# A change to a kernel

A Trainium2 kernel in raw Bass. Each change is traced through the code before it is run; then its result is given, and at the end why.

## The inputs

From the reference program:

~~~python
D_MODEL = 1024
BATCH = 1
SEQ = 1024
DEPTH = 1
MEM_LEN = 256
N_MLSTM_HEADS = 4
MLSTM_HEAD_DIM = 128
MLSTM_WIDTH = N_MLSTM_HEADS * MLSTM_HEAD_DIM
CONV_WIDTH = 4
MLSTM_CHUNK = 128
N_DIFF_HEADS = 4
DIFF_QK_DIM = 64
DIFF_V_DIM = 2 * DIFF_QK_DIM
DIFF_WIDTH = N_DIFF_HEADS * DIFF_V_DIM
Q_BLOCK = 128
N_MEM_HEADS = 4
MEM_HEAD_DIM = 128
MEM_WIDTH = N_MEM_HEADS * MEM_HEAD_DIM
MIX_WIDTH = MLSTM_WIDTH + DIFF_WIDTH + MEM_WIDTH
IN_WIDTHS = (MLSTM_WIDTH, MLSTM_WIDTH, MLSTM_WIDTH,
             2 * N_DIFF_HEADS * DIFF_QK_DIM, 2 * N_DIFF_HEADS * DIFF_QK_DIM, DIFF_WIDTH, DIFF_WIDTH,
             MEM_WIDTH, MEM_WIDTH)
IN_WIDTH = 4608
NORM_EPS = 1e-6
_first_inputs = first_inputs
_narrow_inputs = first_inputs
CHUNK = 64
LEFT_CHUNKS = 8
BAND = (LEFT_CHUNKS + 1) * CHUNK
ATT_HEADS = 8
ATT_HEAD_DIM = 64
ATT_WIDTH = ATT_HEADS * ATT_HEAD_DIM
MAX_REL_DIST = 128
SGU_CHUNK = 128
SGU_GROUPS = 4
SGU_WIDTH = 512
SGU_GROUP_DIM = SGU_WIDTH // SGU_GROUPS
def setup_inputs(seed=0):
    out = dict(first_inputs(seed))
    for name, value in second_inputs(seed + 1).items():
        if name != "x":
            out[name + "_2"] = value
    for name, value in third_inputs(seed + 2).items():
        if name != "x":
            out[name + "_3"] = value
    return out
def setup_inputs(seed=0):
    import zlib
    import numpy as np
    out = dict(_drawn_inputs(seed))
    spreads = {}
    factors = {}
    for name, (base, spread) in spreads.items():
        noise = np.random.default_rng([zlib.crc32(name.encode()), seed]).standard_normal(out[name].shape)
        drawn = base * np.exp(spread * noise) if base else spread * noise
        out[name] = __import__('jax').numpy.asarray(drawn.astype(out[name].dtype))
    for name, factor in factors.items():
        out[name] = (out[name] * factor).astype(out[name].dtype)
    return out
~~~

## The kernel

This version passes the check below. Parts that the changes do not touch are left out, as marked.

~~~python
import math
from contextlib import ExitStack
import concourse.bass as bass
from concourse import mybir
from concourse.alu_op_type import AluOpType as ALU
F32 = mybir.dt.float32
F32R = mybir.dt.float32r
ACT = mybir.ActivationFunctionType
AX = mybir.AxisListType.X
P = 128
D = 1024
KB = D // P
# ... lines 13 to 17 left out
TILES = 16
# ... lines 19 to 29 left out
META = 16
LW = T + META
# ... lines 32 to 89 left out
    at = 0
# ... lines 91 to 101 left out
class Line:
    def __init__(self, eng, sem):
        self.eng, self.sem, self.n = eng, sem, 0
# ... lines 105 to 108 left out
    def wait(self, n=None):
        self.eng.wait_ge(self.sem, self.n if n is None else n)
def wait(eng, sem, n):
    if isinstance(n, int) and n <= 0:
        return
    eng.wait_ge(sem, n)
# ... lines 115 to 117 left out
def build(nc, xT, memT, stream, params, wqkv, sgu, bias2, lru_w, metaT, outT, o_scr, h_scr, blocks=(1, 2, 3)):
    TL, WH = plan(blocks)
    NSLOT = len(TL) // TILES
    with ExitStack() as ctx:
# ... lines 122 to 130 left out
        def L(name, n):
            return S(name), LATER[name][1] + n
        def wait_later(eng, name, n):
            if n > 0:
                eng.wait_ge(*L(name, n))
        def S(name):
            if name in LATER:
                name = LATER[name][0]
            if name not in sems:
                sems[name] = ctx.enter_context(nc.semaphore(name))
            return sems[name]
        base = -(-nc.sbuf_base // 32) * 32
        def at(name, offset, shape, dt=F32):
            return nc.alloc_sbuf_tensor_at(name, shape, dt, offset=base + offset)
        ps = ctx.enter_context(nc.psum_tensor("ps", [P, 8 * BANK], F32))
        RAW = at("raw", 0, [P, 2, TILES, P])
# ... lines 147 to 149 left out
        XHI = at("xhi", X, [P, KB, T], F32R)
        XLO = at("xlo", X + 32768, [P, KB, T], F32R)
        C = X + 66560
        PAR = at("par", C, [P, NPARAM])
        A = C + 8512
# ... lines 155 to 162 left out
        NCOL = small("norm_columns", [P, KB])
# ... lines 164 to 166 left out
        def half(quad, ob):
            c = QUAD * (quad % 2) + 2 * BANK * ob
            return ps[:, c:c + 2 * BANK]
        def free(quad):
            return S(f"quad_free{quad % 2}")
        def freed(quad, ob, loop=None):
# ... lines 173 to 179 stand in the diff
                     diag=at(f"{name}_diag", scr + 12 * n, [P, n]))
            applied = nb if gain else 0
# ... lines 182 to 188 stand in the diff
                norm_counts[step] += k
            return N
        def of(N, step, n):
            return S("norm_" + step), N["before"][step] + n
        def norm_square(act, N, b):
            if b >= 2:
                act.wait_ge(*of(N, "add", b - 1))
            dst = N["acc"][:, :] if b == 0 else N["sq"][:, b % 2, :]
            nc.scalar.activation(dst, N["src"](b), ACT.Square).then_inc(S("norm_sq"), 1)
        def norm_add(dve, N, b):
            if b == 0:
                return
            dve.wait_ge(*of(N, "sq", b + 1))
            if b >= 2:
                dve.wait_ge(*of(N, "add", b - 1))
            nc.vector.tensor_tensor(N["acc"][:, :], N["acc"][:, :], N["sq"][:, b % 2, :], ALU.add)\
# ... lines 205 to 207 left out
        def norm_sum(pe, N):
            norm_columns(pe, N)
            norm_spread(pe, N)
        def norm_columns(pe, N):
            pe.wait_ge(*of(N, "add", N["nb"] - 1))
            for j, w in norm_tiles(N):
                mm = nc.tensor.matmul(ps[0:w, N["bank"] + j:N["bank"] + j + 1], N["acc"][:, P * j:P * j + w],
                                      par("ones", 0, 1), start=True, stop=True)
            mm.then_inc(S("norm_sum"), 1)
        def norm_spread(pe, N):
            pe.wait_ge(*of(N, "diag", 1))
            for c in range(0, N["n"], HALF):
                w, rows = min(HALF, N["n"] - c), min(P, N["n"])
                mm = nc.tensor.matmul(ps[:, N["bank"] + c:N["bank"] + c + w], ONES[0:rows, :], N["diag"][0:rows, c:c + w],
                                      start=True, stop=True)
            mm.then_inc(S("norm_inv"), 1)
        def norm_root(act, N):
            act.wait_ge(*of(N, "sum", 1))
            tiles, rows = len(norm_tiles(N)), min(P, N["n"])
            nc.scalar.activation(NCOL[0:rows, 0:tiles], ps[0:rows, N["bank"]:N["bank"] + tiles], ACT.Sqrt, bias=EPSC[0:rows, :],
                                 scale=1.0 / (N["nb"] * P)).then_inc(S("norm_root"), 1)
        def raw_high(act, N, b):
            nc.scalar.activation(N["hi"](b), N["src"](b), ACT.Copy, scale=N["gain"](b)).then_inc(S("norm_hi"), 1)
        def raw_low(dve, N, b):
            dve.wait_ge(*of(N, "hi", b + 1))
            nc.vector.scalar_tensor_tensor(N["lo"](b), N["src"](b), N["gain"](b), N["hi"](b).bitcast(F32),
                                           ALU.mult, ALU.subtract).then_inc(S("norm_lo"), 1)
        def norm_keep(act, N):
            act.wait_ge(*of(N, "inv", 1))
            nc.scalar.activation(N["kept"][:, :], ps[:, N["bank"]:N["bank"] + N["n"]], ACT.Copy).then_inc(S("norm_kept"), 1)
        def norm_diag(dve, N):
            tiles, rows = len(norm_tiles(N)), min(P, N["n"])
            dve.wait_ge(*of(N, "root", 1))
            nc.vector.reciprocal(NCOL[0:rows, 0:tiles], NCOL[0:rows, 0:tiles]).then_inc(S("norm_recip"), 1)
            dve.wait_ge(*of(N, "recip", 1))
            nc.vector.tensor_tensor(N["diag"][0:rows, :].rearrange("p (j t) -> p j t", j=tiles),
# ... lines 244 to 246 left out
        def norm_inv(dve, N):
            norm_diag(dve, N)
            dve.wait_ge(*of(N, "inv", 1))
            return ps[:, N["bank"]:N["bank"] + N["n"]]
        def norm_apply(dve, N, following=None):
            inv = norm_inv(dve, N)
            for b in range(N["nb"] + 1):
                if b < N["nb"]:
                    dst = N["out"](b) if N["out"] else N["sq"][:, b % 2, :]
                    if not N["out"] and b >= 2:
                        dve.wait_ge(*of(N, "lo", b - 1))
                    nc.vector.scalar_tensor_tensor(dst, N["src"](b), N["gain"](b), inv, ALU.mult, ALU.mult)\
# ... lines 259 to 261 left out
                if b >= 1 and not N["out"]:
                    dve.wait_ge(*of(N, "hi", b))
                    nc.vector.tensor_tensor(N["lo"](b - 1), N["sq"][:, (b - 1) % 2, :], N["hi"](b - 1).bitcast(F32),
                                            ALU.subtract).then_inc(S("norm_lo"), 1)
        def norm_again(dve, N, first, end):
# ... lines 267 to 288 stand in the diff
                nc.scalar.activation(N["hi"](b), N["sq"][:, b % 2, :], ACT.Copy).then_inc(S("norm_hi"), 1)
        def slot_start(pe, slot, loop):
            pe.wait_ge(split_done, up(slot + 1, loop))
        def quad_start(pe, quad, loop=None):
            n = 2 * (quad // 2)
# ... lines 294 to 302 stand in the diff
                q = quad + o // o_per_quad
                if o % o_per_quad == 0:
                    quad_start(pe, q, qloop)
                c0 = QUAD * (q % 2) + 2 * BANK * (o % o_per_quad)
                for n, k in enumerate(ks):
                    if before and (o, n) in before:
                        before[o, n]()
                    s, r = slot + t // TILES, (slot + t // TILES) % 2
                    first = t % TILES == 0
                    if first:
# ... lines 313 to 320 stand in the diff
                            mm = nc.tensor.matmul(ps[:, c0 + c:c0 + c + width], w, x(k, a, width),
                                                  start=(n == 0 and m == 0), stop=(n == len(ks) - 1 and m == 2))
# ... lines 323 to 330 stand in the diff
                if o % o_per_quad == o_per_quad - 1:
                    mm.then_inc(quad_ready, 1)
        def down_tiles(pe, where, n, ready, sloop, qloop):
            slot, quad = where
            order = [(o, k) for o in range(4) for k in range(n - 1)] + [(o, n - 1) for o in range(4)]
            order += [(o, k) for o in range(4, 8) for k in range(n)]
            for o, k in order:
                q = quad + o // 2
                if k == 0 and o % 2 == 0:
                    quad_start(pe, q, qloop)
# ... lines 341 to 343 left out
                first = t % TILES == 0
                if first:
                    slot_start(pe, s, sloop)
                if o == 0:
                    pe.wait_ge(*ready(k))
                w_hi, w_lo = WHI[:, r, t % TILES, :], WLO[:, r, t % TILES, :]
                for m, (w, x) in enumerate(((w_hi, hhi), (w_hi, hlo), (w_lo, hhi))):
                    for a, c in ((0, 0), (HALF, BANK)):
                        mm = nc.tensor.matmul(ps[:, c0 + c:c0 + c + HALF], w, x(k, a, HALF),
                                              start=(k == 0 and m == 0), stop=(k == n - 1 and m == 2))
                        if first:
                            mm.then_inc(slot_used, 1)
                        first = False
                if k == n - 1 and o % 2 == 1:
                    mm.then_inc(quad_ready, 1)
        def token_tiles(pe, where, xhi, xlo, nt=NT):
            slot, quad = where
            for i in range(2):
# ... lines 362 to 364 left out
                first = s > 0
                for tt in range(nt):
# ... lines 367 to 370 left out
                    for kk in range(4):
# ... lines 372 to 374 left out
                        for m, (x, w) in enumerate(((xhi, w_hi), (xhi, w_lo), (xlo, w_hi))):
# ... lines 376 to 379 left out
                            first = False
                    if i == 1 and (tt % 4 == 3 or tt == nt - 1):
                        mm.then_inc(quad_ready, 1)
# ... lines 383 to 400 left out
        def _(pool):
            def split(r, loads, done, used):
                pool.wait_ge(raw_loaded[r], loads)
                if used is not None:
                    pool.wait_ge(slot_used, used)
# ... lines 406 to 423 left out
        if 1 in blocks:
            XS = at("x_in", A, [P, KB, T])
            NRM1 = norm_set("n1", lambda b: XS[:, b, :], T, lambda b: par("norm_g", b), A + 32768, WH["x_m"][1],
                            hi=lambda b: XHI[:, b, :], lo=lambda b: XLO[:, b, :])
            PR = at("pre", A, [P, 12, T])
            XCV = PR[:, 0:4, :]
            QT = at("q_t", A + 16384, [P, H1, T])
            KT = at("k_t", A + 32768, [P, H1, T])
# ... lines 432 to 471 left out
            MXH = at("mem_hi", A + 57344, [P, KB, MEM], F32R)
            MXL = at("mem_lo", A + 65536, [P, KB, MEM], F32R)
            MS = at("mem_in", A + 73728, [P, KB, MEM])
            NRMM = norm_set("nm", lambda b: MS[:, b, :], MEM, lambda b: par("mem_norm_g", b), A + 81920, WH["mem_k"][1],
                            hi=lambda b: MXH[:, b, :], lo=lambda b: MXL[:, b, :])
# ... lines 477 to 503 left out
        def pe_block1(pe):
# ... lines 505 to 511 left out
            for n in range(13):
# ... lines 513 to 523 left out
                if n >= 1:
                    m = n - 1
                    src = KT[:, m % 2, :] if m < 4 else (QT if m < 8 else KT)[:, m % 4, :]
# ... lines 527 to 591 left out
            last = WH["v_d"][1] + 1
# ... lines 593 to 642 left out
            last = WH["q_c"][1] + 1
# ... lines 644 to 673 left out
        def act_block1(act):
# ... lines 675 to 744 left out
            for name, dst, scale in (("q_d", QT, -SCD), ("k_d", KD, 1.0)):
                q0 = WH[name][1]
                for b in range(4):
                    q = q0 + b // 2
                    act.wait_ge(quad_ready, q + 1)
                    nc.scalar.activation(dst[:, b, :], half(q, b % 2), ACT.Copy, scale=scale).then_inc(free(q), 1)
            q0 = WH["v_d"][1]
            for s in range(2):
                act.wait_ge(quad_ready, q0 + s + 1)
                for ob in range(2):
                    nc.scalar.activation(VD[:, 4 * s + 2 * ob:4 * s + 2 * ob + 2, :],
                                         half(q0 + s, ob).rearrange("p (t c) -> p t c", t=2), ACT.Copy).then_inc(free(q0 + s), 1)
# ... lines 757 to 759 left out
            for i in range(n_steps + 3):
# ... lines 761 to 767 left out
                if 1 <= i <= n_steps:
# ... lines 769 to 772 left out
                    nc.scalar.activation(PTD[s % 2][:, 0:n], ps[:, 4 * BANK:4 * BANK + n], ACT.Copy).then_inc(S("d_ptk"), 1)
# ... lines 774 to 793 left out
            for b in range(4):
                q = q0 + b // 2
                act.wait_ge(quad_ready, q + 1)
                nc.scalar.activation(KM[:, b, :], half(q, b % 2)[:, 0:MEM], ACT.Copy).then_inc(free(q), 1)
            q0 = WH["mem_v"][1]
            act.wait_ge(quad_ready, q0 + 1)
            nc.scalar.activation(VM[:, :, :], half(q0, 0).rearrange("p (t c) -> p t c", t=2), ACT.Copy).then_inc(free(q0), 2)
            q0 = WH["q_c"][1]
            for b in range(4):
                q = q0 + b // 2
                act.wait_ge(quad_ready, q + 1)
                nc.scalar.activation(QC[:, b, :], half(q, b % 2), ACT.Copy).then_inc(free(q), 1)
            for j in range(NT + 2):
                if j >= 2:
                    act.wait_ge(S("c_pt"), j - 1)
                    wait(act, S("c_o"), j - 2)
                    nc.scalar.activation(PTC[:, :], ps[:, 4 * BANK:6 * BANK], ACT.Copy).then_inc(S("c_ptk"), 1)
# ... lines 811 to 819 left out
            for zb in range(13):
                if zb < 12:
                    q = q0 + zb // 2
                    act.wait_ge(quad_ready, q + 1)
                    wait(act, S("y_done"), zb)
                    nc.scalar.activation(SIL[:, :], half(q, zb % 2), ACT.Silu).then_inc(free(q), 1)
                if 1 <= zb <= 8:
                    act.wait_ge(S("y_done"), zb)
                    nc.scalar.activation(YH[:, zb - 1, :], PR[:, zb - 1, :], ACT.Copy).then_inc(S("y_hi"), 1)
# ... lines 829 to 831 left out
            for zb in range(8, 12):
                act.wait_ge(S("y_done"), zb + 1)
                nc.scalar.activation(YHC[:, zb - 8, :], PR[:, zb, :], ACT.Copy).then_inc(S("y_hi"), 1)
# ... lines 835 to 839 left out
        def dve_block1(dve):
# ... lines 841 to 845 left out
            dve.wait_ge(quad_ready, WH["x_m"][1] + 1)
# ... lines 847 to 1025 left out
            for zb in range(13):
# ... lines 1027 to 1030 left out
                if 1 <= zb <= 8:
                    dve.wait_ge(S("y_hi"), zb)
                    dve.wait_ge(S("y_done"), zb)
                    nc_v.tensor_tensor(YL[:, zb - 1, :], PR[:, zb - 1, :], YH[:, zb - 1, :].bitcast(F32), ALU.subtract)\
                        .then_inc(S("y_lo"), 1)
            for zb in range(8, 12):
                dve.wait_ge(S("y_hi"), zb + 1)
                nc_v.tensor_tensor(YL[:, zb, :], PR[:, zb, :], YHC[:, zb - 8, :].bitcast(F32), ALU.subtract)\
                    .then_inc(S("y_lo"), 1)
            for b in range(KB):
                q = WH["out_1"][1] + b // 2
                dve.wait_ge(quad_ready, q + 1)
                dve.wait_ge(S(f"x_again{b // 2}"), 16)
                nc_v.tensor_tensor(HX[:, b, :], HX[:, b, :], half(q, b % 2), ALU.add).then_inc(free(q), 1)
                if b >= 1:
                    norm_add(dve, NRMF, b - 1)
            norm_add(dve, NRMF, KB - 1)
            norm_apply(dve, NRMF, NRM2 if 2 in blocks else None)
        HH = at("hidden_hi", A + 49152, [P, 4, T], F32R)
        HL = at("hidden_lo", A + 65536, [P, 4, T], F32R)
        FA = at("ff_act", A + 32768, [P, 2, T])
# ... lines 1052 to 1070 stand in the diff
                eng.wait_ge(S("f3_x"), up(blocks_before + j + 1, loop and (loop[0], 4)))
        def act_group(act, k, n, up_quad, blocks_before, loop, N=None):
# ... lines 1073 to 1108 stand in the diff
                made(dve, k, j, up_quad, blocks_before, loop, first)
                dve.wait_ge(S(k + "_hi"), up(blocks_before + j + 1, bl))
                nc.vector.tensor_tensor(HL[:, j, :], FT[:, j % 2, :], HH[:, j, :].bitcast(F32), ALU.subtract)\
# ... lines 1112 to 1117 stand in the diff
                    norm_add(dve, N, b - 1)
            if N:
                norm_add(dve, N, KB - 1)
        def layer(k):
            b, ff = (2, FF2) if k == "f2" else (3, FF3)
            slots, quads = (6, 8) if k == "f2" else (4, 8)
            return lambda g: (WH[f"up_{b}_{g}"], WH[f"down_{b}_{g}"]), ff // 4, ff % 4, slots, quads
# ... lines 1125 to 1130 stand in the diff
                pe_group(pe, k, rest, *at_group(full), 4 * full, None)
# ... lines 1132 to 1137 stand in the diff
                act_group(act, k, rest, at_group(full)[0][1], 4 * full, None)
        def dve_groups(dve, k, stream_tile, first, N):
            at_group, full, rest, slots, quads = layer(k)
            up_q, down_q = at_group(0)[0][1], at_group(0)[1][1]
            last = full if rest else full - 1
            dve_group(dve, k, 4, up_q, down_q, 0, None, stream_tile, first=first)
            with dve.Fori(1, last) as i:
                dve_group(dve, k, 4, up_q, down_q, 0, (i, slots, quads), stream_tile)
            dve_group(dve, k, rest or 4, at_group(last)[0][1], at_group(last)[1][1], 4 * last, None, stream_tile, N)
        if 2 in blocks:
            NRM2 = norm_set("n2", lambda b: H[:, b, :], T, lambda b: par("norm_mix_2", b), A + 32768, WH["q_2"][1],
                            hi=lambda b: XHI[:, b, :], lo=lambda b: XLO[:, b, :])
# ... lines 1150 to 1173 left out
            NRMG = norm_set("n2g", lambda b: H2[:, b, :], T, lambda b: par("norm_ffn_2", b), A + 32768, WH["up_2_0"][1],
                            hi=lambda b: XHI[:, b, :], lo=lambda b: XLO[:, b, :], spread_at=A + 81920)
# ... lines 1176 to 1184 left out
        def pe_block2(pe):
# ... lines 1186 to 1189 left out
            last = WH["v_2"][1] + 1
# ... lines 1191 to 1233 left out
            for pair in range(2):
                feature_tiles(pe, WH[f"gate_0{pair}"], 4, range(KB), xhi, xlo)
                feature_tiles(pe, WH[f"branch_0{pair}"], 4, range(4), ahi, alo,
                              ready=(lambda n: (S("att_lo"), n + 1)) if pair == 0 else None)
            token_tiles(pe, WH["vs_2"], xhi, xlo)
            feature_tiles(pe, WH["u_2"], 4, range(KB), xhi, xlo)
            last = WH["u_2"][1] + 1
# ... lines 1241 to 1250 left out
            for pair in range(2):
                feature_tiles(pe, WH[f"gate_1{pair}"], 4, range(KB), xhi, xlo)
                feature_tiles(pe, WH[f"branch_1{pair}"], 4, range(4), shi, slo,
                              ready=(lambda n: (S("sgu_lo_done"), n + 1)) if pair == 0 else None)
            feature_tiles(pe, WH["out_2"], 8, range(KB), xhi, xlo, ready=lambda n: (S("mg_lo"), n + 1), last=S("mg_used"))
            pe_groups(pe, "f2", NRMG)
            norm_sum(pe, NRMO)
        def act_block2(act):
# ... lines 1259 to 1263 left out
            for b in range(KB):
                if 1 in blocks:
                    act.wait_ge(*of(NRMF, "x", b + 1))
# ... lines 1267 to 1272 left out
            nc.scalar.activation(BIAS[:, :, :], BIAS[:, :, :], ACT.Copy, scale=-1.0).then_inc(S("bias_turned"), 1)
            act.wait_ge(S("h_spilled"), 16)
            for name, dst, scale in (("q_2", Q2, -(64.0 ** -0.5)), ("k_2", K2, 1.0)):
                q0 = WH[name][1]
                for b in range(4):
                    q = q0 + b // 2
                    act.wait_ge(quad_ready, q + 1)
                    nc.scalar.activation(dst[:, b, :], half(q, b % 2), ACT.Copy, scale=scale).then_inc(free(q), 1)
            q0 = WH["v_2"][1]
            for s in range(2):
                act.wait_ge(quad_ready, q0 + s + 1)
                for ob in range(2):
                    nc.scalar.activation(V2[:, 4 * s + 2 * ob:4 * s + 2 * ob + 2, :],
                                         half(q0 + s, ob).rearrange("p (t c) -> p t c", t=2), ACT.Copy).then_inc(free(q0 + s), 1)
            n_steps = len(STEPS2)
            for i in range(n_steps + 2):
                if i >= 2:
# ... lines 1290 to 1293 left out
                    nc.scalar.activation(PT2[:, s % 3, 0:n], ps[:, 4 * BANK:4 * BANK + n], ACT.Copy).then_inc(S("a_ptk"), 1)
# ... lines 1295 to 1301 left out
            for b in range(4):
                nc.scalar.activation(ATH[:, b, :], AT[:, b, :], ACT.Copy).then_inc(S("att_hi_done"), 1)
            def gates(branch, pair):
                q0 = WH[f"gate_{branch}{pair}"][1]
                for b in range(4):
                    q = q0 + b // 2
                    act.wait_ge(quad_ready, q + 1)
                    if pair:
                        before = WH[f"branch_{branch}0"][1] + b // 2
                        act.wait_ge(free(before), freed(before, b % 2))
# ... lines 1312 to 1321 left out
            for s in range(2):
                act.wait_ge(quad_ready, q0 + s + 1)
                for ob in range(2):
                    nc.scalar.activation(VS[:, 4 * s + 2 * ob:4 * s + 2 * ob + 2, :],
                                         half(q0 + s, ob).rearrange("p (t c) -> p t c", t=2), ACT.Gelu_apprx_tanh)\
# ... lines 1327 to 1330 left out
            for b in range(4):
                q = q0 + b // 2
                act.wait_ge(quad_ready, q + 1)
                nc.scalar.activation(U2[:, b, :], half(q, b % 2), ACT.Gelu_apprx_tanh).then_inc(free(q), 1)
            for g in range(4):
# ... lines 1336 to 1338 left out
                nc.scalar.activation(SH[:, g, :], U2[:, g, :], ACT.Copy).then_inc(S("sgu_hi_done"), 1)
# ... lines 1340 to 1344 left out
            for b in range(KB):
                act.wait_ge(S("merged"), b + 1)
                nc.scalar.activation(XHI[:, b, :], MG[:, b, :], ACT.Copy).then_inc(S("mg_hi"), 1)
            def out_square(b):
                q = WH["out_2"][1] + b // 2
                act.wait_ge(free(q), freed(q, b % 2))
                norm_square(act, NRMG, b)
            def out_high(b):
                if b < KB - 1:
                    act.wait_ge(*L("mg_used", b + 1))
                raw_high(act, NRMG, b)
            for b in range(6):
                out_square(b)
            for b in range(6):
                out_high(b)
            for b in range(6, KB):
                out_square(b)
# ... lines 1362 to 1369 stand in the diff
                q = q0 + b // 2
                act.wait_ge(free(q), freed(q, b % 2))
                norm_square(act, NRMO, b)
            norm_root(act, NRMO)
        def dve_block2(dve):
# ... lines 1375 to 1408 left out
            def merge(branch, pair):
                for b in range(4):
                    q, o = WH[f"branch_{branch}{pair}"][1] + b // 2, 4 * pair + b
                    gate = WH[f"gate_{branch}{pair}"][1] + b // 2
                    dve.wait_ge(quad_ready, q + 1)
                    dve.wait_ge(free(gate), freed(gate, b % 2))
                    if branch == 0:
                        nc.vector.tensor_tensor(MG[:, o, :], SG[:, b, :], half(q, b % 2), ALU.mult).then_inc(free(q), 1)
                    else:
                        wait(dve, S("merged"), o)
                        nc.vector.tensor_tensor(TMG[:, :], SG[:, b, :], half(q, b % 2), ALU.mult).then_inc(free(q), 1)
# ... lines 1420 to 1435 left out
            for tt in range(NT):
                x = VS[:, tt, :]
                nc.vector.tensor_scalar(x, x, MV2[:, tt, 0:1], MV2[:, tt, 1:2], ALU.subtract, ALU.mult).then_inc(S("vn"), 1)
# ... lines 1439 to 1453 left out
            for g in range(4):
                dve.wait_ge(S("sgu_hi_done"), g + 1)
                nc.vector.tensor_tensor(SL[:, g, :], U2[:, g, :], SH[:, g, :].bitcast(F32), ALU.subtract)\
# ... lines 1457 to 1459 left out
            for b in range(KB):
                dve.wait_ge(S("mg_hi"), b + 1)
                nc.vector.tensor_tensor(XLO[:, b, :], MG[:, b, :], XHI[:, b, :].bitcast(F32), ALU.subtract).then_inc(S("mg_lo"), 1)
            dve.wait_ge(S("h2_loaded"), 16)
            for b in range(KB):
                q = WH["out_2"][1] + b // 2
                dve.wait_ge(quad_ready, q + 1)
                nc.vector.tensor_tensor(H2[:, b, :], H2[:, b, :], half(q, b % 2), ALU.add).then_inc(free(q), 1)
                if 1 <= b < 6:
                    norm_add(dve, NRMG, b - 1)
                if b == 5:
                    norm_add(dve, NRMG, 5)
                    for i in range(6):
                        raw_low(dve, NRMG, i)
            norm_add(dve, NRMG, KB - 2)
            raw_low(dve, NRMG, KB - 2)
            norm_add(dve, NRMG, KB - 1)
# ... lines 1477 to 1485 stand in the diff
            H2I = H2 if 2 in blocks else at("h2", A, [P, KB, T])
            MT = at("meta", A + 49152, [P, KB, META])
            XH3 = at("xhi3", X, [P, KB, LW], F32R)
            XL3 = at("xlo3", X + 33280, [P, KB, LW], F32R)
            FIRST3 = WH[PAIRS3[0][0]][1]
            NRM3M = norm_set("n3m", lambda b: MT[:, b, :], META, lambda b: par("norm_mix_g_3", b), A + 49664, FIRST3,
                             hi=lambda b: XH3[:, b, 0:META], lo=lambda b: XL3[:, b, 0:META])
            NRM3 = norm_set("n3", lambda b: H2I[:, b, :], T, lambda b: par("norm_mix_g_3", b), A + 32768, FIRST3,
                            hi=lambda b: XH3[:, b, META:LW], lo=lambda b: XL3[:, b, META:LW])
# ... lines 1495 to 1521 left out
            NRMP = norm_set("n3p", lambda b: H3[:, b, :], T, lambda b: par("norm_mlp_g_3", b), A + 54336, WH["up_3_0"][1],
                            hi=lambda b: XHI[:, b, :], lo=lambda b: XLO[:, b, :], bank=2, spread_at=A + 81920)
# ... lines 1524 to 1536 left out
        def pe_out(pe, name, o, ready=None):
# ... lines 1538 to 1545 left out
            for k in range(KB):
                if ready:
                    pe.wait_ge(*ready(k))
# ... lines 1549 to 1555 left out
            mm.then_inc(quad_ready, 1)
# ... lines 1557 to 1564 left out
        def pe_block3(pe):
            norm_sum(pe, NRM3M)
            norm_sum(pe, NRM3)
            pe.wait_ge(*of(NRM3M, "lo", KB))
# ... lines 1569 to 1589 left out
            last = QUAD3["l", 3]
# ... lines 1591 to 1622 left out
            def lru_half(o, between=None):
                c0 = MINE + 2 * BANK * (o % 2)
                wait_later(pe, "lh_kept", o - 1)
                for k in range(4):
# ... lines 1627 to 1630 left out
                    first = t % TILES == 0
# ... lines 1632 to 1636 left out
                    for m, (w, x) in enumerate(((w_hi, xhi), (w_hi, xlo), (w_lo, xhi))):
                        for a in (0, HALF):
# ... lines 1639 to 1642 left out
                            first = False
# ... lines 1644 to 1674 left out
            feature_tiles(pe, WH["out_3b"], 8, range(4, 8), xhi, xlo, ready=lambda n: L("cc_lo", n + 1), last=S("cc_used"),
                          before={(1, 0): rms_sums, (1, 2): rms_columns, (2, 0): rms_spread, (3, 0): lambda: pe.wait_ge(*L("cc_inv_kept", 1))})
            pe_groups(pe, "f3", NRMP)
            norm_sum(pe, NRME)
        def act_block3(act):
# ... lines 1680 to 1684 left out
            else:
                act.wait_ge(*of(NRMO, "sum", 1))
# ... lines 1687 to 1693 left out
            for b in range(KB):
                if 2 in blocks:
                    act.wait_ge(*of(NRMO, "x", b + 1))
# ... lines 1697 to 1706 left out
            def keep(kind, b, dst, pad, func):
                q = QUAD3[kind, b]
                act.wait_ge(quad_ready, q + 1)
# ... lines 1710 to 1721 left out
            def keep_l(b):
                q = QUAD3["l", b]
                act.wait_ge(S("c_gated"), 4)
                act.wait_ge(quad_ready, q + 1)
# ... lines 1726 to 1806 left out
            for b in range(4):
                act.wait_ge(*L("l_scaled", b + 1))
                nc.scalar.activation(XHI[:, b, :], YLW[:, b, META:LW], ACT.Copy).then_inc(S("l_hi"), 1)
            act.wait_ge(*L("l_lo", 4))
            act.dma_start(HL3[1][:, :, :], h_blocks[:, 4:8, :]).then_inc(S("h3_loaded1"), 16)
            def keep_half(o):
                act.wait_ge(*L("lh_ready", o + 1))
                c0 = MINE + 2 * BANK * (o % 2)
                nc.scalar.activation(HL3[o // 4][:, o % 4, :], ps[:, c0:c0 + T], ACT.Copy).then_inc(S("lh_kept"), 1)
# ... lines 1816 to 1828 left out
            for b in range(4):
                act.wait_ge(*L("cc_moved", 2 * (b + 1)))
                nc.scalar.activation(CCO[:, b, :], CCO[:, b, :], ACT.Silu, bias=par("cc_ln_b_3", b),
                                     scale=par("cc_ln_g_3", b)).then_inc(S("cc_silu"), 1)
                act.wait_ge(S("cc_silu"), b + 1)
                nc.scalar.activation(XHI[:, 4 + b, :], CCO[:, b, :], ACT.Copy, scale=par("out_norm_cc_g_3", b))\
# ... lines 1835 to 1843 left out
            nc.scalar.activation(INVC[:, :], ps[:, OTHER + 2 * BANK:OTHER + 2 * BANK + T], ACT.Copy).then_inc(S("cc_inv_kept"), 1)
            def out_square(b):
                act.wait_ge(*L("h3_done", b + 1))
                norm_square(act, NRMP, b)
            def out_high(b):
                if 4 <= b < KB - 1:
                    act.wait_ge(*L("cc_used", b - 3))
                raw_high(act, NRMP, b)
# ... lines 1852 to 1856 left out
            out_high(4)
            out_high(5)
            out_square(6)
            out_square(7)
            out_high(6)
# ... lines 1862 to 1869 stand in the diff
                q = q0 + b // 2
                act.wait_ge(free(q), freed(q, b % 2))
                norm_square(act, NRME, b)
            norm_root(act, NRME)
        def dve_block3(dve):
# ... lines 1875 to 1883 left out
            dve.wait_ge(*of(NRM3, "lo", KB))
# ... lines 1885 to 1895 left out
            def kept(kind, b):
# ... lines 1897 to 2002 left out
            nc.vector.scalar_tensor_tensor(VCOL[:, :], s2, 1.0 / (4 * P), VCOL[:, :], ALU.mult, ALU.subtract).then_inc(S("cc_var"), 1)
# ... lines 2004 to 2013 left out
            def cc_low(b):
                dve.wait_ge(*L("cc_hi", b + 1))
                nc.vector.scalar_tensor_tensor(XLO[:, 4 + b, :], CCO[:, b, :], par("out_norm_cc_g_3", b),
                                               XHI[:, 4 + b, :].bitcast(F32), ALU.mult, ALU.subtract).then_inc(S("cc_lo"), 1)
# ... lines 2018 to 2031 left out
            for b in range(KB):
                q = WH["out_3b"][1] + b // 2
                dve.wait_ge(quad_ready, q + 1)
                nc.vector.tensor_tensor(H3[:, b, :], half(q, b % 2), INVC[:, :], ALU.mult).then_inc(free(q), 1)
                dve.wait_ge(free(q), freed(q, b % 2))
                nc.vector.tensor_tensor(H3[:, b, :], H3[:, b, :], HL3[b // 4][:, b % 4, :], ALU.add).then_inc(S("h3_done"), 1)
                if 1 <= b < 6:
                    norm_add(dve, NRMP, b - 1)
                if 1 <= b < 5:
                    raw_low(dve, NRMP, b - 1)
                if b == 5:
                    norm_add(dve, NRMP, 5)
                    raw_low(dve, NRMP, 4)
                    raw_low(dve, NRMP, 5)
            norm_add(dve, NRMP, KB - 2)
            norm_add(dve, NRMP, KB - 1)
            raw_low(dve, NRMP, KB - 2)
# ... lines 2049 to 2061 stand in the diff
        def _(pe):
            if 1 in blocks:
                pe_block1(pe)
            if 2 in blocks:
                pe_block2(pe)
            if 3 in blocks:
# ... lines 2068 to 2077 left out
        def _(act):
# ... lines 2079 to 2085 left out
            for b in range(KB):
                act.wait_ge(*of(NRME, "x", b + 1))
# ... lines 2088 to 2101 left out
        at, n = PARAMS[name]
# ... lines 2103 to 2147 left out
~~~

## The check

Each version is built for the chip and then run in the instruction-level simulator with its race detector on. The run must end, and the outputs must be finite and agree with the reference within bounds. A version can fail by a data race, a semaphore race, a deadlock, NaN or inf, wrong values, a read of memory that it has not written, or a refusal by the build. The simulator fills memory that was never written with NaN and refuses most reads of bytes that still belong to an earlier tile.

## Change 1, to the kernel above

~~~diff
--- before.py
+++ after.py
@@ -173,7 +173,7 @@
             return up(2 * (quad // 2) + ob + 1, loop)
         quad_ready, split_done, slot_used, hi_done = S("quad_ready"), S("split_done"), S("slot_used"), S("hi_done")
         raw_loaded = [S("raw_loaded0"), S("raw_loaded1")]
-        norm_counts = dict(sq=0, add=0, sum=0, root=0, recip=0, diag=0, inv=0, x=0, hi=0, lo=0, used=0, kept=0)
+        norm_counts = dict(sq=0, add=0, sum=0, root=0, recip=0, diag=0, inv=0, x=0, hi=0, lo=0, kept=0)
         def norm_set(name, src, n, gain, scr, before, nb=KB, hi=None, lo=None, out=None, bank=0, spread_at=None):
             N = dict(bank=QUAD * ((before + 1) % 2) + BANK * bank, src=src, n=n, gain=gain, nb=nb, hi=hi, lo=lo, out=out, before=dict(norm_counts),
                      sq=at(f"{name}_sq", scr, [P, 2, n]), acc=at(f"{name}_acc", scr + 8 * n, [P, n]),
@@ -182,7 +182,7 @@
             cut = (2 * nb if spread_at else nb) if hi else 0
             if spread_at:
                 N["kept"] = at(f"{name}_spread", spread_at, [P, n])
-                norm_counts["used"] += nb - 1
+                N["again"] = at(f"{name}_again", A + 32768, [P, 2, n])
                 norm_counts["kept"] += 1
             for step, k in (("sq", nb), ("add", nb - 1), ("sum", 1), ("root", 1), ("recip", 1), ("diag", 1),
                             ("inv", 1), ("x", applied), ("hi", cut), ("lo", cut)):
@@ -267,22 +267,19 @@
             for b in range(first, end):
                 if b >= 2:
                     dve.wait_ge(*of(N, "lo", KB + b - 1))
-                nc.vector.scalar_tensor_tensor(N["sq"][:, b % 2, :], N["src"](b), N["gain"](b), N["kept"][:, :],
+                nc.vector.scalar_tensor_tensor(N["again"][:, b % 2, :], N["src"](b), N["gain"](b), N["kept"][:, :],
                                                ALU.mult, ALU.mult).then_inc(S("norm_x"), 1)
                 if b >= 1:
                     norm_low_again(dve, N, b - 1)
         def norm_low_again(dve, N, b):
             dve.wait_ge(*of(N, "hi", KB + b + 1))
-            nc.vector.tensor_tensor(N["lo"](b), N["sq"][:, b % 2, :], N["hi"](b).bitcast(F32), ALU.subtract)\
+            nc.vector.tensor_tensor(N["lo"](b), N["again"][:, b % 2, :], N["hi"](b).bitcast(F32), ALU.subtract)\
                 .then_inc(S("norm_lo"), 1)
         def norm_hi_again(act, N, last_raw):
+            act.wait_ge(quad_ready, last_raw + 1)
             for b in range(KB):
                 act.wait_ge(*of(N, "x", b + 1))
-                if b < KB - 1:
-                    act.wait_ge(*of(N, "used", b + 1))
-                else:
-                    act.wait_ge(quad_ready, last_raw + 1)
-                nc.scalar.activation(N["hi"](b), N["sq"][:, b % 2, :], ACT.Copy).then_inc(S("norm_hi"), 1)
+                nc.scalar.activation(N["hi"](b), N["again"][:, b % 2, :], ACT.Copy).then_inc(S("norm_hi"), 1)
         def norm_hi(act, N):
             for b in range(N["nb"]):
                 act.wait_ge(*of(N, "x", b + 1))
@@ -294,9 +291,7 @@
             if loop is not None or n > 0:
                 pe.wait_ge(free(quad), up(n, loop))
         def feature_tiles(pe, where, outs, ks, xhi, xlo, chunks=((0, HALF, 0), (HALF, HALF, BANK)), ready=None,
-                          qloop=None, sloop=None, o_per_quad=2, before=None, raw=None, last=None):
-            if raw:
-                ready = lambda n: of(raw[0], "lo", n + 1)
+                          qloop=None, sloop=None, o_per_quad=2, before=None, last=None):
             slot, quad = where
             t = 0
             for o in range(outs):
@@ -313,8 +308,6 @@
                         slot_start(pe, s, sloop)
                     if ready and o == 0:
                         pe.wait_ge(*ready(n))
-                    if raw and o == raw[1]:
-                        pe.wait_ge(*of(raw[0], "lo", KB + n + 1))
                     w_hi, w_lo = WHI[:, r, t % TILES, :], WLO[:, r, t % TILES, :]
                     for m, (w, x) in enumerate(((w_hi, xhi), (w_hi, xlo), (w_lo, xhi))):
                         for a, width, c in chunks:
@@ -323,8 +316,6 @@
                             if first and (s > 0 or sloop is not None):
                                 mm.then_inc(slot_used, 1)
                             first = False
-                    if raw and o == raw[1] - 1 and n < KB - 1:
-                        mm.then_inc(S("norm_used"), 1)
                     if last and o == outs - 1 and n < len(ks) - 1:
                         mm.then_inc(last, 1)
                     t += 1
@@ -1052,19 +1043,19 @@
         FT = at("ff_tmp", A + 40960, [P, 2, T])
         hhi = lambda k, a, w: HH[:, k, a:a + w]
         hlo = lambda k, a, w: HL[:, k, a:a + w]
-        RAW_OUTS = 2
         def pe_group(pe, k, n, up_where, down_where, blocks_before, loop, N=None):
             sl = loop and (loop[0], loop[1])
             ql = loop and (loop[0], loop[2])
             outs = 2 * n if k == "f2" else n
-            before = N and {(0, 5 if k == "f2" else 6): lambda: norm_columns(pe, N), (1, 2): lambda: norm_spread(pe, N)}
+            before = N and {(0, 7): lambda: norm_columns(pe, N), (1, 2): lambda: norm_spread(pe, N),
+                            (2, 0): lambda: pe.wait_ge(*of(N, "kept", 1))}
             feature_tiles(pe, up_where, outs, range(KB), xhi, xlo, sloop=sl, qloop=ql, o_per_quad=outs // n,
-                          before=before, raw=N and (N, RAW_OUTS))
+                          before=before, ready=N and (lambda m: of(N, "lo", m + 1)))
             bl = loop and (loop[0], n)
             down_tiles(pe, down_where, n, lambda m: (S(k + "_lo"), up(blocks_before + m + 1, bl)), sl, ql)
         def made(eng, k, j, up_quad, blocks_before, loop, N):
-            if k == "f2" and N and j == 0:
-                eng.wait_ge(*L("ff_x", 1))
+            if k == "f2" and N:
+                eng.wait_ge(*L("ff_x", j + 1))
             elif k == "f2":
                 eng.wait_ge(free(up_quad + j), freed(up_quad + j, 1, loop and (loop[0], loop[2])))
             else:
@@ -1073,36 +1064,41 @@
             ql, bl = loop and (loop[0], loop[2]), loop and (loop[0], n)
             for j in range(n):
                 q = up_quad + j
-                if N and k == "f2" and j == 0:
+                if N and k == "f2":
                     act.wait_ge(free(q), freed(q, 0))
-                    nc.scalar.activation(FA[:, 0, :], FA[:, 0, :], ACT.Silu).then_inc(S("ff_raw"), 1)
-                elif not N or k == "f2" or j >= RAW_OUTS:
+                    nc.scalar.activation(FA[:, j % 2, :], FA[:, j % 2, :], ACT.Silu).then_inc(S("ff_raw"), 1)
+                elif not N:
                     act.wait_ge(quad_ready, up(q + 1, ql))
                     nc.scalar.activation(FA[:, j % 2, :], half(q, 0), ACT.Silu if k == "f2" else ACT.Relu)\
                         .then_inc(free(q), 1 if k == "f2" else 2)
                 made(act, k, j, up_quad, blocks_before, loop, N)
                 nc.scalar.activation(HH[:, j, :], FT[:, j % 2, :], ACT.Copy).then_inc(S(k + "_hi"), 1)
+            if N:
+                norm_hi_again(act, N, up_quad + n - 1)
         def relu_raw(dve, N, j, q):
             dve.wait_ge(quad_ready, q + 1)
             nc.vector.scalar_tensor_tensor(FA[:, j % 2, :], half(q, 0), 0.0, N["kept"][:, :], ALU.max, ALU.mult)\
                 .then_inc(free(q), 2)
+        AGAIN = {0: (0, 4), 2: (4, 5), 4: (5, KB)}
         def dve_group(dve, k, n, up_quad, down_quad, blocks_before, loop, stream_tile, N=None, first=None):
             ql, bl = loop and (loop[0], loop[2]), loop and (loop[0], n)
             for j in range(n):
                 q = up_quad + j
                 if j >= 2:
                     dve.wait_ge(S(k + "_lo"), up(blocks_before + j - 1, bl))
-                if k == "f2" and first and j == 0:
+                if k == "f2" and first:
                     dve.wait_ge(quad_ready, q + 1)
-                    nc.vector.tensor_tensor(FA[:, 0, :], half(q, 0), first["kept"][:, :], ALU.mult).then_inc(free(q), 1)
-                    nc.vector.tensor_tensor(FT[:, 0, :], half(q, 1), first["kept"][:, :], ALU.mult).then_inc(free(q), 1)
-                    dve.wait_ge(*L("ff_raw", 1))
+                    nc.vector.tensor_tensor(FA[:, j % 2, :], half(q, 0), first["kept"][:, :], ALU.mult).then_inc(free(q), 1)
+                    nc.vector.tensor_tensor(FT[:, j % 2, :], half(q, 1), first["kept"][:, :], ALU.mult).then_inc(free(q), 1)
+                    dve.wait_ge(*L("ff_raw", j + 1))
                     dve.wait_ge(free(q), freed(q, 1))
-                    nc.vector.tensor_tensor(FT[:, 0, :], FA[:, 0, :], FT[:, 0, :], ALU.mult).then_inc(S("ff_x"), 1)
+                    nc.vector.tensor_tensor(FT[:, j % 2, :], FA[:, j % 2, :], FT[:, j % 2, :], ALU.mult).then_inc(S("ff_x"), 1)
                 elif k == "f2":
                     dve.wait_ge(free(q), freed(q, 0, ql))
                     nc.vector.tensor_tensor(FT[:, j % 2, :], FA[:, j % 2, :], half(q, 1), ALU.mult).then_inc(free(q), 1)
                 else:
+                    if first:
+                        relu_raw(dve, first, j, q)
                     dve.wait_ge(free(q), freed(q, 1, ql))
                     nc.vector.tensor_tensor(FT[:, j % 2, :], FA[:, j % 2, :], FA[:, j % 2, :], ALU.mult)\
                         .then_inc(S(k + "_x"), 1)
@@ -1112,6 +1108,10 @@
                     .then_inc(S(k + "_lo"), 1)
             for b in range(KB):
                 q = down_quad + b // 2
+                if first and b in AGAIN:
+                    norm_again(dve, first, *AGAIN[b])
+                if first and b == 5:
+                    norm_low_again(dve, first, KB - 1)
                 dve.wait_ge(quad_ready, up(q + 1, ql))
                 nc.vector.tensor_tensor(stream_tile[:, b, :], stream_tile[:, b, :], half(q, b % 2), ALU.add).then_inc(free(q), 1)
                 if N and b >= 1:
@@ -1125,6 +1125,7 @@
         def pe_groups(pe, k, N):
             at_group, full, rest, slots, quads = layer(k)
             pe_group(pe, k, 4, *at_group(0), 0, None, N)
+            pe.wait_ge(*of(N, "lo", 2 * KB))
             with pe.Fori(1, full) as i:
                 pe_group(pe, k, 4, *at_group(0), 0, (i, slots, quads))
             if rest:
@@ -1132,6 +1133,7 @@
         def act_groups(act, k, N):
             at_group, full, rest, slots, quads = layer(k)
             act_group(act, k, 4, at_group(0)[0][1], 0, None, N)
+            act.wait_ge(*of(N, "lo", 2 * KB))
             with act.Fori(1, full) as i:
                 act_group(act, k, 4, at_group(0)[0][1], 0, (i, slots, quads))
             if rest:
@@ -1362,8 +1364,6 @@
                 out_high(b)
             norm_root(act, NRMG)
             norm_keep(act, NRMG)
-            norm_hi_again(act, NRMG, WH["up_2_0"][1])
-            act.wait_ge(*of(NRMG, "lo", 2 * KB))
             act_groups(act, "f2", NRMG)
             q0 = WH[f"down_2_{(FF2 - 1) // 4}"][1]
             for b in range(KB):
@@ -1477,9 +1477,6 @@
             raw_low(dve, NRMG, KB - 1)
             norm_diag(dve, NRMG)
             dve.wait_ge(*of(NRMG, "kept", 1))
-            norm_again(dve, NRMG, 0, KB)
-            norm_low_again(dve, NRMG, KB - 1)
-            dve.wait_ge(*of(NRMG, "lo", 2 * KB))
             dve_groups(dve, "f2", H2, NRMG, NRMO)
             norm_apply(dve, NRMO)
         if 3 in blocks:
@@ -1862,8 +1859,6 @@
             out_high(7)
             norm_root(act, NRMP)
             norm_keep(act, NRMP)
-            norm_hi_again(act, NRMP, WH["up_3_0"][1] + RAW_OUTS - 1)
-            act.wait_ge(*of(NRMP, "lo", 2 * KB))
             act_groups(act, "f3", NRMP)
             q0 = WH[f"down_3_{FF3 // 4 - 1}"][1]
             for b in range(KB):
@@ -2049,13 +2044,6 @@
             raw_low(dve, NRMP, KB - 1)
             norm_diag(dve, NRMP)
             dve.wait_ge(*of(NRMP, "kept", 1))
-            up_q = WH["up_3_0"][1]
-            relu_raw(dve, NRMP, 0, up_q)
-            norm_again(dve, NRMP, 0, 5)
-            relu_raw(dve, NRMP, 1, up_q + 1)
-            norm_again(dve, NRMP, 5, KB)
-            norm_low_again(dve, NRMP, KB - 1)
-            dve.wait_ge(*of(NRMP, "lo", 2 * KB))
             dve_groups(dve, "f3", H3, NRMP, NRME)
             norm_apply(dve, NRME)
         @block.tensor
~~~

### Trace

1. Hunks in order.
- `norm_counts` loses `used`, and `norm_set` adds `again` at A+32768, [P,2,n].
- `norm_again`, `norm_low_again` and `norm_hi_again` move from `sq` to `again`. The hi copies now share one `quad_ready` wait, replacing `norm_used`.
- `feature_tiles` loses `raw`, with its `lo` waits and `norm_used` increments.
- `pe_group` calls `norm_columns` at (0,7), `norm_spread` at (1,2) and a `kept` wait at (2,0), with `ready` on `lo`.
- `made`, `act_group` and `dve_group` treat every j of group 0 as raw. `ff_raw` and `ff_x` therefore go from 1 to 4 increments.
- `AGAIN` spreads the renormalisation over the down loop.
- `pe_groups` and `act_groups` wait `lo` 2*KB before the loop. Blocks 2 and 3 lose their pre-group renormalisation.

2. Bytes. T = 1024, so `again` covers A+32768..A+40960, exactly FA. FT covers 40960..49152, HH 49152..65536, HL 65536..81920, and `kept` starts at 81920. For NRMG, `sq` is also FA, `acc` is FT[0], and `diag` (scr+12n = A+45056) is FT[1]. For NRMP, scr is A+54336, so `sq`, `acc` and `diag` lie inside HH and HL. This explains why `again` is separate from `sq`: HH is live during down. Overlaid tensors at fixed offsets are already the kernel's form, and no space is added.

3. Can group 0 overwrite `sq`, `acc` or `diag` too early? DVE waits `kept` before `dve_groups`. `kept` follows `inv` (spread has read diag), which follows diag, root, sum (columns has read acc) and add 7. ACT itself has waited `inv` in `norm_keep` before it writes HH. Both overlays are closed.

4. PSUM. The norm sits in the other quad from up quad q0. In f2 (bank 0), o=0,1 write q0 and o=2 starts q0+1, over the norm banks. The line `(2, 0): lambda: pe.wait_ge(*of(N, "kept", 1))` runs before o=2's first matmul, so ACT's read is over. In f3 the norm has banks 2-3 of the other quad, while o=1 uses banks 0-1 (one output per quad). `norm_spread` in the middle of o=1 has its own banks, and its start flag clears bits only there. The earlier tenant of the norm banks is freed: `norm_columns` waits add 7, hence square 8, which waits `free(q)` or `h3_done`.

5. Does the PE prologue close a cycle? At (0,7) PE waits add 7 and then `lo` 8. DVE issues `norm_add` 7 and `raw_low` 7 without needing `sum`. ACT does `out_high(7)`, then root. At (1,2) PE waits diag, which DVE issues after root. ACT keeps after `inv`. No party waits on a later PE step. The removed `ready = lambda n: of(raw[0], "lo", n + 1)` is restored as `lambda m: of(N, "lo", m + 1)`.

6. Group 0 of f2, j=0. DVE waits q+1, writes FA[0] and FT[0], each adding 1 to `free(q)`. ACT waits `freed(q, 0)`, does Silu, and raises `ff_raw` to 1. DVE waits that and `freed(q, 1)`, which proves both writes complete, multiplies, and raises `ff_x` to 1. ACT then makes HH[0], and DVE makes HL[0]. At j=2 the wait `f2_lo` >= 1 orders reuse of FA[0] and FT[0]: lo 0 came after hi 0 and hi 0 after `ff_x` 1. At j=3 the counts are 4. Could `free` be satisfied by a wrong increment? Both come from DVE in order, and quad q-2 of the same parity contributed its full 2 earlier.

7. f3. `relu_raw` at each j waits q+1, writes FA[j%2], and adds 2 to `free(q)`. The square waits `freed(q, 1)`, so the read follows the write. o=2 needs q0 freed by `relu_raw` 0, which needs `kept`, which needs (1,2), earlier on PE. At j>=2, `f3_lo` j-1 protects FA and FT. ACT skips its relu for every j through `elif not N`, so no quad is freed twice. The factor inv is positive, so max(raw,0)*inv equals relu of the normalised product. In f2, both gate and value are scaled once.

8. XHI overwritten while up matmuls read it? `norm_hi_again(act, N, up_quad + n - 1)` waits quad_ready q0+4. f2 has 8 outputs at 2 per quad and f3 has 4 at 1 per quad, so each makes 4 quads and all up reads are complete. XLO follows through hi.

9. `again` against FA's last users: the final DVE read of FA signals `ff_x` or `f3_x`. ACT's hi waits it, and DVE has waited that hi before lo 3. Only then does `norm_again(0, 4)` write.

10. AGAIN run by hand.
- At b=0: x0, x1, low0, x2 (waits lo KB+1), low1, x3 (lo KB+2), low2.
- At b=2: x4 (waits lo KB+3), low3.
- At b=4: x5, low4, x6, low5, x7, low6. At b=5: low7.
- Eight x, eight hi and eight lo result, matching `norm_counts`.

Does the residual add spoil a source first? H[0..3] are read before add 0, H[4] before add 2, and H[5..7] before add 4. Each low's hi wait follows its x, so completion is proved before add b for 0-3 and 5-7. For H[4], low4 is inside the b=4 call, before add 4. This closes.

11. Down-phase liveness. DVE at b=0 waits on ACT, which needs q0+4 and its own HH copies. PE's down quads need up quads freed, already done by DVE. Quad down+2 needs adds 0 and 1, which precede low4. PE's `lo` 2*KB wait comes after all its down matmuls, so no cycle arises.

12. Removed waits. ACT's `lo` 2*KB wait moves to after group 0 and before the loop's first FA write, so DVE's reads of `again` are over. PE has the same wait before reading normalised XHI and XLO. DVE's own removed wait protected nothing DVE writes in the loop: it does not write `again` or XLO there, and its FT bytes differ.

13. The `LATER` table is left out. Whether another name continues on the semaphore behind `ff_x` or `ff_raw` after a count of 1, or on `norm_used`, cannot be seen. Printed uses show none.

14. Operands are fp32 SBUF or a single PSUM input on DVE, as the Trainium skill's PSUM page requires. `relu_raw` has PSUM in0 and SBUF in1.

15. No printed line breaks. The riskiest access is `again` over FA with in-place residual updates; it is closed by the hi waits in `norm_low_again` and by `act.wait_ge(*of(N, "lo", 2 * KB))`. The remaining doubt is the unseen semaphore offsets. The forecast is a pass.

Verdict before the run: it passes the check (chance of passing: 84 in 100).

### Result

The version passed the check. It also gave the right result on a Trainium2 chip.

## Why change 1 passed

A near version failed with a data race:

~~~text
PsumBankConflict: PSUM bank conflict (core 0): PE WRITE(ps) and the earlier Activation READ(ps) both use PSUM bank 0, partitions 0-31, and nothing orders them: the earlier instruction is Activation instruction #562 and engine PE is only synchronized with Activation instructions through #561.
Prior Instruction I-15974 : ACT Activation wait:S[norm_inv]>=5 out=[dt.float32@n2g_spread_289_set:[[1024, 128], [1, 1024]]] in=[dt.float32@ps_set:[[4096, 128], [1, 1024]], 0, 1, 0] func=ActivationFunctionType.Copy  update:S[norm_kept]++1
[cut]
~~~

From that version to this one:

~~~diff
--- before.py
+++ after.py
@@ -1048,5 +1048,6 @@
             ql = loop and (loop[0], loop[2])
             outs = 2 * n if k == "f2" else n
-            before = N and {(0, 7): lambda: norm_columns(pe, N), (1, 2): lambda: norm_spread(pe, N)}
+            before = N and {(0, 7): lambda: norm_columns(pe, N), (1, 2): lambda: norm_spread(pe, N),
+                            (2, 0): lambda: pe.wait_ge(*of(N, "kept", 1))}
             feature_tiles(pe, up_where, outs, range(KB), xhi, xlo, sloop=sl, qloop=ql, o_per_quad=outs // n,
                           before=before, ready=N and (lambda m: of(N, "lo", m + 1)))
~~~

The weak place is PSUM in f2's group 0. `N["bank"]` puts the norm in the quad opposite `up_quad`, and `norm_keep` makes ACT read T columns there. With two outputs per quad, o=2 opens q0+1, the same quad. Its `quad_start` waits only on `free`, which counts releases by the quad's earlier tenants. `norm_keep` increments `norm_kept` instead, so that wait says nothing about its read.

The line that holds is `(2, 0): lambda: pe.wait_ge(*of(N, "kept", 1))`, which runs before o=2's first matmul. The near version lacks just this entry. Its message names the read: `n2g_spread` out, `ps` in, bank 0, `update:S[norm_kept]++1`, with PE synchronized only through #561 and the read at #562. The PE write is likely o=2's first matmul, since its instruction is cut.

In the kernel before the change, PE waited `of(raw[0], "lo", KB + n + 1)` at o=2. That lo follows an x which DVE issues only after waiting `kept`. Removing `raw` took this order away.

In f3, o=1 and o=3 use banks 0-1 of the norm's quad and the norm has `bank=2`, so that hazard is absent there. The rule, from the Trainium skill's PSUM page and the message: two engines on one bank and quadrant need an order.

The trace in hindsight. Step 4 decided it: it names o=2 opening q0+1 "over the norm banks" and the `kept` wait that runs first, which is the order the near version lost. Step 15 ranks `again` over FA as riskiest, but the near failure was in PSUM. Recounted, the offsets (FA 32768..40960, diag at 45056), four up quads per group, and eight x, hi and lo all hold. Step 13 leaned on the unprinted `LATER` table; the passing run settles that doubt for this version in the simulator, and the chip run gave the right result.

To carry over. When a change removes waits from a PE loop, find each other-engine read of a PSUM bank that the loop later reuses, and check that a remaining wait covers that read, since a bank's free count may not include it.
